# A change to a kernel

A Trainium2 kernel in Tile. Each change is traced through the code before it is run; then its result is given, and at the end why.

## The inputs

From the reference program:

~~~python
D_MODEL = 1024
BATCH = 1
SEQ = 512
DEPTH = 2
N_MIXERS = 2
N_SSD_LAYERS = (DEPTH + 1) // 2
N_HGRN_LAYERS = DEPTH // 2
SSD_EXPAND = 2
SSD_D_INNER = SSD_EXPAND * D_MODEL
SSD_HEAD_DIM = 64
SSD_N_HEADS = SSD_D_INNER // SSD_HEAD_DIM
SSD_N_GROUPS = 4
SSD_HEADS_PER_GROUP = SSD_N_HEADS // SSD_N_GROUPS
SSD_D_STATE = 128
SSD_CONV_WIDTH = 4
SSD_CHUNK = 128
SSD_BC_DIM = SSD_N_GROUPS * SSD_D_STATE
SSD_CONV_DIM = SSD_D_INNER + 2 * SSD_BC_DIM
SSD_IN_DIM = SSD_D_INNER + SSD_CONV_DIM + SSD_N_HEADS
HGRN_EXPAND = 128
HGRN_N_HEADS = D_MODEL // HGRN_EXPAND
HGRN_HEAD_V = D_MODEL // HGRN_N_HEADS
HGRN_CHUNK = 64
HGRN_IN_DIM = 4 * D_MODEL
D_FF = 4 * D_MODEL
PLE_DIM = 256
DEEPNORM_ALPHA = (2.0 * DEPTH) ** 0.25
DEEPNORM_BETA = (8.0 * DEPTH) ** -0.25
LN_EPS = 1e-5
RMS_EPS = 1e-5
kernel_name = "hybrid_ssd_hgrn2_deepnorm_trunk"
~~~

The reference program's inputs, by name, type and shape:

~~~text
x: float32 [1, 512, 1024]
p: float32 [2, 1, 512, 256]
ssd_w_in: float32 [1, 1024, 5152]
ssd_conv_w: float32 [1, 4, 3072]
ssd_conv_b: float32 [1, 3072]
ssd_dt_bias: float32 [1, 32]
ssd_a_log: float32 [1, 32]
ssd_d: float32 [1, 32]
ssd_norm_w: float32 [1, 2048]
ssd_w_out: float32 [1, 2048, 1024]
hgrn_w_in: float32 [1, 1024, 4096]
hgrn_lower_bounds: float32 [1, 1024]
hgrn_norm_w: float32 [1, 128]
hgrn_w_out: float32 [1, 1024, 1024]
ln_g: float32 [2, 2, 1024]
ln_b: float32 [2, 2, 1024]
mlp_w1: float32 [2, 1024, 4096]
mlp_w2: float32 [2, 4096, 1024]
ple_w_proj: float32 [2, 256, 1024]
ple_w_gate: float32 [2, 1024, 1024]
~~~

## The kernel

This version passes the check below. Parts that the changes do not touch are left out, as marked.

~~~python
from contextlib import ExitStack
import numpy as np
import concourse.bass as bass
from concourse import mybir
from concourse._compat import with_exitstack
F32 = mybir.dt.float32
F32R = mybir.dt.float32r
U8 = mybir.dt.uint8
AF = mybir.ActivationFunctionType
ALU = mybir.AluOpType
PSUM = bass.MemoryType.PSUM
P = 128
T = 512
NCH = 4
D = 1024
DI = 2048
NG = 4
FF = 4096
PLE = 256
ALPHA = 4.0 ** 0.25
EPS = 1e-5
LEAD = 100
RAWS = 3
FIRST = 1000
SOON = 40
TURN = 200
PERIODS = ("TTTTTTTT",) + 3 * ("TTQTQTQTQTQTQTQ",) + ("QQQQQQQ",)
SUMS = (150, 300, 300, 300)
JOBS = "q0 q1 v0 q2 q3 g0 q4 q5 v1 q6 q7 g1 o".split()
LEADIN = 6.0
GAPS = (6.0, 12.0, 9.0, 9.0), (11.0, 10.0, 10.0, 10.0), (12.0, 11.0, 11.0, 11.0), (10.0, 9.0, 5.0, 4.0), (4.0, 4.0, 5.0, 0.0)
CONSTS = dict(ident=P, triu=P, eps=1, convw=96, convb=24, dskip=16, snw=16, dtc=2, hlb=8, hnw=1)
@with_exitstack
def trunk(ctx: ExitStack, tc, a):
    nc = tc.nc
    pool = lambda name, bufs, **kw: ctx.enter_context(tc.tile_pool(name=name, bufs=bufs, **kw))
    cpool = pool("consts", 1)
    raws = pool("raws", RAWS)
    whip = pool("whip", 6)
    wlop = pool("wlop", 6)
    b8 = pool("b8", 9)
    accp = pool("accp", 1)
    w4 = pool("w4", 2)
    sm = pool("sm", 2)
    pad = pool("pad", 1)
    psj = pool("psj", 4, space=PSUM)
    pst = pool("pst", 1, space=PSUM)
    psy = pool("psy", 1, space=PSUM)
    psm = pool("psm", 1, space=PSUM)
    uid = [0]
    def nm(s):
        uid[0] += 1
        return f"{s}_{uid[0]}"
    def mk(p, shape, tag, dt=F32, **kw):
        return p.tile(list(shape), dt, tag=tag, name=nm(tag), **kw)
    def f32(t):
        return t.bitcast(F32)
    two = dict(cv=2, cm=2, cbm=2, pv=2)
    mlp = dict(r=8, blk=2, sg=2)
    bufs = dict(ssd=dict(two, xs=3, sz=3, btok=2, xdt=2, xw=2, ecs=2, ss=2), mlp0=mlp, hgrn=dict(qx=2, f=2, k=4, qo=2, qt=4, xc=2, gg=2, tot=4, sc=2, scd=2, btok=2), mlp1=mlp)
    phase = []
    def begin(name):
        if phase:
            phase[1].__exit__(None, None, None)
            phase.clear()
        phase.append(tc.tile_pool(name=name, bufs=1, reuse_waits="tile"))
        phase.append(phase[0].__enter__())
        phase.reverse()
        phase.append(bufs[name])
    def tmp(tag, shape, dt=F32):
        return mk(phase[0], shape, tag, dt, bufs=phase[2].get(tag, 1))
    def bank(p, tag):
        return mk(p, [P, T], tag)
    def bc(ap, axis, n):
        v = ap.unsqueeze(axis)
        shape = list(v.shape)
        shape[axis] = n
        return v.to_broadcast(shape)
    def unit(src, lead=LEAD):
        n = src.shape[1]
        with tc.high_priority(offset=lead):
            raw = mk(raws, [P, 1024], "raw")
            nc.sync.dma_start(raw[:, :n], src)
        return split(raw[:, :n], lead)
    def split(f, lead=LEAD):
        n = f.shape[1]
        with tc.high_priority(offset=lead):
            hi = mk(whip, [P, 1024], "whi", F32R)
            nc.scalar.copy(hi[:, :n], f)
            lo = mk(wlop, [P, 1024], "wlo", F32R)
            nc.vector.tensor_sub(lo[:, :n], f, f32(hi[:, :n]))
        return hi, lo
    def mm3(out, sh, sl, mh, ml, start, stop, **kw):
        nc.tensor.matmul(out, sh, mh, start=start, stop=False, **kw)
        nc.tensor.matmul(out, sh, ml, start=False, stop=False, **kw)
        nc.tensor.matmul(out, sl, mh, start=False, stop=stop, **kw)
    class Split:
        def __init__(self, n):
            self.hi = [mk(b8, [P, 4, T], "b8", F32R) for _ in range((n + 3) // 4)]
            self.lo = [mk(b8, [P, 4, T], "b8", F32R) for _ in range((n + 3) // 4)]
        def h(self, k, sl=slice(0, T)):
            return self.hi[k // 4][:, k % 4, sl]
        def l(self, k, sl=slice(0, T)):
            return self.lo[k // 4][:, k % 4, sl]
    def project(src, xs, ps, m=P, tok=slice(0, T)):
        hi, lo = src
        for k in range(8):
            c = slice(k * m, (k + 1) * m)
            mm3(ps[:m, tok], hi[:, c], lo[:, c], xs.h(k, tok), xs.l(k, tok), k == 0, k == 7)
    nc.gpsimd.memset(mk(pad, [P, 16], "pad"), 0.0)
    begin("ssd")
    acc = mk(accp, [P, NCH, D], "acc")
    zero = tmp("y", [P, P])
    with tc.high_priority(offset=FIRST + 100):
        nc.vector.memset(zero, 0.0)
        rest = bank(psm, "pm")
# ... lines 117 to 119 left out
    early = [(mk(whip, [P, 4, 256], "whi", F32R), mk(wlop, [P, 4, 256], "wlo", F32R)) for _ in range(2)]
    with tc.high_priority(offset=FIRST):
        slots = [acc[:, k, 0:768] for k in range(4)]
        slots += [mk(w4, [P, 2, T], "ab"[k % 2]).rearrange("p a t -> p (a t)")[:, 0:768] for k in range(4)]
        for k in range(8):
            nc.sync.dma_start(slots[k], a["xw"][k])
            if k == 3:
                dtw = mk(raws, [P, 1024], "raw")
                nc.sync.dma_start(dtw[:, :256], a["wdt"])
        for k in range(8):
            hi, lo = (v[:, k % 4, :] for v in early[k // 4])
            x, w = slots[k][:, 0:T], slots[k][:, T:768]
            nc.scalar.copy(x_s.h(k), x)
            if k == 0:
                nc.vector.tensor_copy(hi, w)
            else:
                nc.scalar.copy(hi, w)
            nc.vector.tensor_sub(lo, w, f32(hi))
            nc.vector.tensor_sub(x_s.l(k), x, f32(x_s.h(k)))
    cst = mk(cpool, [P, sum(CONSTS.values())], "cst")
    nc.sync.dma_start(cst, a["cst"])
    cols, at = {}, 0
    for name, n in CONSTS.items():
# ... lines 143 to 152 left out
    def ln_params(i):
        g = mk(w4, [P, D], "a")
        b = mk(w4, [P, D], "b")
        nc.sync.dma_start(g, a["ln"][2 * i : 2 * i + 1, :].to_broadcast([P, D]))
        nc.sync.dma_start(b, a["ln"][2 * i + 1 : 2 * i + 2, :].to_broadcast([P, D]))
        return g, b
    def layer_norm(c, gb, sums, junk):
# ... lines 160 to 182 left out
    def transpose_split(src, dst, c):
# ... lines 184 to 189 left out
        for q, pt in enumerate(pts):
            v = pt.rearrange("p (j t) -> p j t", j=4)
            h = dst.hi[q][:, :, sl]
            with tc.high_priority(offset=TURN):
                nc.scalar.copy(h, v)
                nc.vector.tensor_sub(dst.lo[q][:, :, sl], v, f32(h))
    def out_part(units, n, xs, c, h, first, scale, last=False, sums=None):
        sl = slice(c * P, (c + 1) * P)
        ps = bank(psj, "pj")
        for k in range(n):
            hi, lo = units[k // 2]
            ks = slice((k % 2) * 512, (k % 2 + 1) * 512)
            mm3(ps, xs.h(k, sl), xs.l(k, sl), hi[:, ks], lo[:, ks], k == 0, k == n - 1)
        d = acc[:, c, h * 512 : (h + 1) * 512]
        with tc.high_priority(offset=SOON if last else 0):
            if scale is not None:
                nc.vector.scalar_tensor_tensor(d, ps, scale[:, c : c + 1], d, ALU.mult, ALU.add)
            elif sums is not None:
                nc.vector.tensor_tensor_reduce(d, ps, d, 1.0, 0.0, ALU.add, ALU.add, sums[:, c, h : h + 1])
            elif first:
                nc.vector.scalar_tensor_tensor(d, d, ALPHA, ps, ALU.mult, ALU.add)
            else:
                nc.vector.tensor_add(d, ps, d)
    def out_project(w, xs, first, after=None, turned=None, sums=None, scale=None):
        if after is not None:
            units = [unit(w[i]) for i in range(4)]
            for c in range(NCH):
                for h in range(2):
                    out_part(units[2 * h : 2 * h + 2], 4, xs, c, h, first, scale, True, sums)
                after(c)
                turned(c)
        else:
            for h in range(2):
                units = [unit(w[2 * h + i]) for i in range(2)]
                for c in range(NCH):
                    out_part(units, 4, xs, c, h, first, scale)
    def norm(i, junk=lambda: tmp("sg", [P, T])):
        gb = ln_params(i)
        h_s = Split(8)
        sums = mk(sm, [P, NCH, 2], "lnsum") if i else None
        def chunk(c):
            with tc.high_priority(offset=SOON if c < 2 or i % 2 == 0 else 0):
                layer_norm(c, gb, sums, junk)
        return h_s, chunk, lambda c: transpose_split(acc[:, c, :], h_s, c), sums
    def half_blocks(blk, z0, z1, p):
        ks = slice(2 * p, 2 * p + 2)
        a11, a12, a21, a22 = z0[:, :, 256:], z1[:, :, 256:], z0[:, :, :256], z1[:, :, :256]
        def put(name, f):
            hi, lo = blk[name][:, 0, ks, :], blk[name][:, 1, ks, :]
            nc.scalar.copy(hi, f)
            nc.vector.tensor_sub(lo, f, f32(hi))
        put("a11", a11)
        put("a22", a22)
        nc.vector.tensor_add(a22, a21, a22)
        put("a12", a12)
        nc.vector.tensor_sub(a21, a11, a21)
        nc.vector.tensor_sub(a11, a22, a11)
        nc.vector.tensor_sub(a12, a12, a11)
        put("s2", a11)
        put("s3", a21)
        put("s1", a22)
        put("s4", a12)
    def weight_sums(w, lead):
        t = [[None, None] for _ in range(4)]
        def load(i, u, src):
            t[i][u] = tmp("r", [P, 1024])
            nc.sync.dma_start(t[i][u], src)
        with tc.high_priority(offset=lead):
            for u in range(2):
                load(0, u, w[0][1][u])
                load(2, u, w[1][1][u])
                nc.vector.tensor_sub(t[2][u], t[2][u], t[0][u])
                load(1, u, w[0][0][u])
                nc.vector.tensor_sub(t[0][u], t[0][u], t[1][u])
                nc.vector.tensor_add(t[1][u], t[2][u], t[1][u])
            for u in range(2):
                load(3, u, w[1][0][u])
                nc.vector.tensor_sub(t[3][u], t[3][u], t[1][u])
        return t
    def block_product(w, blk, lead, first, after=None, turns=None, sums=None):
        t1, t2, t3, t4 = weight_sums(w, lead)
        seen = set() if first else {(i, j) for i in range(2) for j in range(2)}
        banks = {}
        def product(x, f, name, start, i, j, turns=None):
            us = [split(v) if f in (t1, t2, t3, t4) else unit(v) for v in f]
            if start:
                banks[name] = [bank(psy, "py%d" % c) if name == "x" else bank(psj, "pj") for c in range(2)]
            t = blk[x]
            for c in range(2):
                ps = banks[name][c]
                sl = slice(c * P, (c + 1) * P)
                for k in range(4):
                    hi, lo = us[k // 2]
                    ks = slice((k % 2) * 512, (k % 2 + 1) * 512)
                    w_ = hi[:, ks], lo[:, ks]
                    mm3(ps, t[:, 0, k, sl], t[:, 1, k, sl], *w_, start and k == 0, k == 3, skip_group_check=True)
                    if turns and (c, k) == (0, 3):
                        turns()
                d = acc[:, 2 - 2 * i + c, j * 512 : (j + 1) * 512]
                with tc.high_priority(offset=SOON if after else 0):
                    if after and f in (w[1][0], t1, t4, w[1][1]):
                        nc.vector.tensor_tensor_reduce(
                            d, ps, d, 1.0, 0.0, ALU.add, ALU.add, sums[:, 2 - 2 * i + c, j : j + 1]
                        )
                    elif (i, j) in seen:
                        nc.vector.tensor_add(d, ps, d)
                    else:
                        nc.vector.scalar_tensor_tensor(d, d, ALPHA, ps, ALU.mult, ALU.add)
            seen.add((i, j))
        p1 = lambda: product("a11", w[0][0], "x", True, 0, 0)
        p2 = lambda: product("a12", w[1][0], "z", True, 0, 0)
        p6 = lambda: product("s2", t2, "x", False, 1, 0)
        p7 = lambda: product("s3", t3, "y", True, 1, 1)
        p5 = lambda: product("s1", t1, "x", False, 1, 1)
        p4 = lambda: product("a22", t4, "y", False, 1, 0)
        p3 = lambda: product("s4", w[1][1], "x", False, 0, 1, turns)
        for f in (p1, p7, p6, p4, p5, p2, p3) if after else (p1, p2, p6, p7, p5, p4, p3):
            f()
            if after and f is p5:
                after(0), after(1)
            if after and f is p3:
                after(2), after(3)
            yield
    def mlp_and_gate(layer, h_s, last):
        w1, w2 = a[f"w1_{layer}"], a[f"w2_{layer}"]
        blocks = {}
        def hidden(g):
            names = ("a11", "a12", "a22", "s1", "s2", "s3", "s4")
            blocks[g] = {
                n: tmp("blk", [P, 2, 4, 256], F32R) if n in ("s3", "s4") else mk(b8, [P, 2, 4, 256], "b8", F32R)
                for n in names
            }
            for p in range(2):
                tiles = [4 * (2 * g + r) + 2 * p + i for r in range(2) for i in range(2)]
                us = []
                if g == p == 0:
                    for m in tiles:
                        us.append((unit(w1[m]), bank(psj, "pj")))
                        project(us[-1][0], h_s, us[-1][1], tok=slice(0, 256))
                zs = []
                for r in range(2):
                    z = mk(w4, [P, 2, T], "ab"[r])
                    for i in range(2):
                        if us:
                            u, ps = us[2 * r + i]
                            project(u, h_s, ps, tok=slice(256, 512))
                        else:
                            ps = bank(psj, "pj")
                            project(unit(w1[tiles[2 * r + i]]), h_s, ps)
                        nc.scalar.activation(z[:, i], ps, AF.Relu)
                        if i == 1:
                            nc.scalar.activation(z, z, AF.Square)
                            zs.append(z)
                            if r == 1:
                                half_blocks(blocks[g], *zs, p)
                        yield
        for g, period in enumerate(PERIODS):
            if g < 4:
                tiles = hidden(g)
            if g > 0:
                if g == 4:
                    h_s, after, turned, sums = norm(2 * layer + 1)
                    p_s = (mk(w4, [P, 2, T], "a", F32R), mk(w4, [P, 2, T], "b", F32R))
                    praw = mk(raws, [P, 1024], "raw")
                    nc.sync.dma_start(praw, a[f"pT_{layer}"].rearrange("p k t -> p (k t)"))
                    praw = praw.rearrange("p (k t) -> p k t", k=2)
                    nc.scalar.copy(p_s[0], praw)
                    nc.vector.tensor_sub(p_s[1], praw, f32(p_s[0]))
                w = [[[w2[8 * g - 8 + 4 * i + 2 * j + u] for u in range(2)] for j in range(2)] for i in range(2)]
                products = block_product(w, blocks.pop(g - 1), SUMS[g - 1], g == 1, *((after, lambda: turned(0), sums) if g == 4 else ()))
            for op in period:
                next(tiles if op == "T" else products)
        x_n = None if last else Split(8)
        late = []
        def turn(h, c):
            sl = slice(c * P, (c + 1) * P)
            pt = bank(pst, "pt")
            for j in range(4):
                nc.tensor.transpose(pt[:, j * P : (j + 1) * P], acc[:, c, h * 512 + j * P : h * 512 + (j + 1) * P], ident)
            v = pt.rearrange("p (j t) -> p j t", j=4)
            hh = x_n.hi[h][:, :, sl]
            nc.scalar.copy(hh, v)
            nc.vector.tensor_sub(x_n.lo[h][:, :, sl], v, f32(hh))
        pps = {}
        def proj(c, pu):
            pp = pps[c] = bank(*((psj, "pj") if c > 1 and pps else (psy, "py%d" % (c % 2))))
            for k in range(2):
                ks = slice(k * 512, (k + 1) * 512)
                mm3(pp, p_s[0][:, k, c * P : (c + 1) * P], p_s[1][:, k, c * P : (c + 1) * P], pu[0][:, ks], pu[1][:, ks], k == 0, k == 1)
        for h in range(2):
            pu = unit(a[f"wp_{layer}"][h])
            gu = [unit(a[f"wg_{layer}"][4 * h + j]) for j in range(4)]
            for c in range(NCH):
                sl = slice(c * P, (c + 1) * P)
                if h == c == 0:
                    for i in range(NCH):
                        proj(i, pu)
                        if i == 1:
                            turned(1)
                if h == 1:
                    proj(c, pu)
                pp = pps.pop(c)
                pg = bank(psj, "pj")
                sg = tmp("sg", [P, T])
                parts = 2 if last and h == 1 and c == NCH - 1 else 1
                for i in range(parts):
                    n = 512 // parts
                    if i:
                        pg = bank(psj, "pj")
                    cs = slice(i * n, (i + 1) * n)
                    for k in range(8):
                        ks = slice((k % 2) * 512 + i * n, (k % 2) * 512 + (i + 1) * n)
                        mh, ml = gu[k // 2][0][:, ks], gu[k // 2][1][:, ks]
                        mm3(pg[:, cs], h_s.h(k, sl), h_s.l(k, sl), mh, ml, k == 0, k == 7)
                        if h == 0 and c < 2 and k == 2:
                            turned(c + 2)
                    nc.scalar.activation(sg[:, cs], pg[:, cs], AF.Sigmoid)
                    nc.vector.tensor_mul(sg[:, cs], pp[:, cs], sg[:, cs])
                    fs = slice(h * 512 + i * n, h * 512 + (i + 1) * n)
                    d = acc[:, c, fs]
                    nc.vector.tensor_add(d, sg[:, cs], d)
                    if last:
                        nc.sync.dma_start(a["out"][c * P : (c + 1) * P, fs], d)
                while late:
                    late.pop(0)()
                if not last:
                    late.append(lambda h=h, c=c: turn(h, c))
        return x_n, late
    ps = bank(psj, "pj")
    first = [bank(psy, "py0"), bank(psy, "py1")]
    for k in range(8):
        if k == 6:
            for i in range(8):
                for c in range(NCH):
                    nc.tensor.matmul(
                        ps[32 * c : 32 * c + 32, 0:P],
                        dtw[:, 32 * i : 32 * i + 32],
                        slots[i][:, c * P : (c + 1) * P],
                        start=i == 0,
                        stop=i == 7,
                        skip_group_check=True,
                    )
        parts = [tuple(v[:, k % 4, i * P : (i + 1) * P] for v in early[k // 4]) for i in range(2)]
        if k == 0:
            for out, (hi, lo) in zip(first, parts):
                nc.tensor.matmul(out, hi, x_s.h(0), start=True, stop=False)
            for out, (hi, lo) in zip(first, parts):
                nc.tensor.matmul(out, lo, x_s.h(0), start=False, stop=False)
            for out, (hi, lo) in zip(first, parts):
                nc.tensor.matmul(out, hi, x_s.l(0), start=False, stop=False)
        else:
            for out, (hi, lo) in zip(first, parts):
                mm3(out, hi, lo, x_s.h(k), x_s.l(k), False, k == 7)
    row = lambda tag: tmp(tag, [P, P])
    dtb, alog = dtc[:, 0:1], dtc[:, 1:2]
    pre = ps[:, 0:P]
    ab = row("xs")
    nc.scalar.activation(ab, pre, AF.Abs, bias=dtb)
    nc.scalar.activation(ab, ab, AF.Exp, scale=-1.0)
    vb = row("sz")
    nc.vector.tensor_scalar(vb, pre, dtb, 0.0, ALU.add, ALU.max)
    up = row("cv")
    nc.vector.tensor_scalar_add(up, ab, 1.0)
    r1 = row("cbm")
    nc.vector.scalar_tensor_tensor(r1, up, -1.0, ab, ALU.add, ALU.subtract)
    ru = row("cbm")
    nc.vector.reciprocal(ru, up)
    nc.vector.tensor_mul(r1, r1, ru)
    nc.scalar.activation(up, up, AF.Ln)
    nc.vector.tensor_sub(up, up, r1)
    dt = row("xdt")
    nc.vector.tensor_add(dt, vb, up)
    ea = mk(cpool, [P, 1], "ea")
    nc.scalar.activation(ea, alog, AF.Exp)
    da = row("xs")
    nc.vector.tensor_scalar(da, dt, ea, -1.0, ALU.mult, ALU.mult)
    cs = row("y")
    nc.vector.tensor_tensor_scan(cs, ones_l, da, 0.0, ALU.mult, ALU.add)
    csd = a["csd"]
    for c in range(NCH):
        nc.sync.dma_start(csd[:, c * P : (c + 1) * P], cs[32 * c : 32 * c + 32, :])
    wt = row("sz")
    nc.scalar.activation(wt, cs, AF.Exp, scale=-1.0, bias=cs[:, P - 1 : P])
    nc.vector.tensor_mul(wt, wt, dt)
    def dt_tail():
        pt = bank(psm, "pm")
        for i, src in enumerate((dt, wt, cs)):
            nc.tensor.transpose(pt[:, i * P : (i + 1) * P], src, ident)
        t = mk(cpool, [P, 3, NCH, 32], "toks")
        nc.vector.tensor_copy(t, pt[:, : 3 * P].rearrange("p (i c h) -> p i c h", i=3, c=NCH))
        return [t[:, i] for i in range(3)]
    def conv_silu(ps, i, out):
        cv = tmp("cv", [P, T])
        nc.scalar.activation(cv, ps, AF.Identity, scale=convw[:, i, 3:4], bias=convb[:, i : i + 1])
        for k in range(3):
            d = 3 - k
            nc.vector.scalar_tensor_tensor(cv[:, d:], ps[:, : T - d], convw[:, i, k : k + 1], cv[:, d:], ALU.mult, ALU.add)
        nc.scalar.activation(out, cv, AF.Silu)
    wssd = a["wssd"]
    def projected(i):
        if i < 2:
            return first[i]
        ps = bank(psj, "pj")
        project(unit(wssd[i - 2]), x_s, ps)
        return ps
    def bc_group(g):
        bcm = []
        for which in range(2):
            ps = projected(10 * g + which)
            t = tmp(("bm", "cm")[which], [P, T])
            conv_silu(ps, 16 + 4 * which + g, t)
            bcm.append(t)
        return bcm
    def bc_prep(bcm, pt, spare):
        bm, cm = bcm
        for c in range(3):
            nc.tensor.transpose(pt[:, c * P : (c + 1) * P], bm[:, c * P : (c + 1) * P], ident)
        btok = tmp("btok", [P, 3, P])
        nc.scalar.copy(btok, pt[:, : 3 * P].rearrange("p (c n) -> p c n", c=3))
        pc = bank(psy, spare)
        for c in range(NCH):
            sl = slice(c * P, (c + 1) * P)
            nc.tensor.matmul(pc[:, sl], bm[:, sl], cm[:, sl], start=True, stop=True)
        cbm = tmp("cbm", [P, T])
        nc.vector.tensor_mul(
            cbm.rearrange("p (c l) -> p c l", c=NCH), pc.rearrange("p (c l) -> p c l", c=NCH), bc(triu, 1, NCH)
        )
        return btok, cbm, cm
    toks = []
    prep, live, decay = {}, {}, {}
    def x_part(j):
        ps = projected(10 * (j // 4) + 2 + 2 * (j % 4))
        xs = tmp("xs", [P, T])
        conv_silu(ps, j, xs)
        live[j] = [xs]
    def z_part(j):
        ps = projected(10 * (j // 4) + 3 + 2 * (j % 4))
        sz = tmp("sz", [P, T])
        nc.scalar.activation(sz, ps, AF.Silu)
        live[j].append(sz)
    def load_decay(j):
        csb = mk(w4, [P, 2, T], "a")
        nc.sync.dma_start(csb, bass.AP(tensor=csd.tensor, offset=csd.offset + 2 * j * T, ap=[[0, P], [T, 2], [1, T]]))
        decay[j] = csb
    def turn_x(j, pt):
        dt_tok, w_tok, cs_tok = toks
        xs = live[j][0]
        for c in range(NCH):
            nc.tensor.transpose(pt[:, c * P : (c + 1) * P], xs[:, c * P : (c + 1) * P], ident)
        hs = slice(2 * j, 2 * j + 2)
        ptv = pt.rearrange("p (c h q) -> p c h q", c=NCH, h=2)
        xw = tmp("xw", [P, 3, 2, 64])
        nc.vector.tensor_mul(xw, ptv[:, 0:3], bc(w_tok[:, 0:3, hs], 3, 64))
        xdt = tmp("xdt", [P, NCH, 2, 64])
        nc.vector.tensor_mul(xdt, ptv, bc(dt_tok[:, :, hs], 3, 64))
        live[j] += [xw, xdt]
    def decays(j):
        dt_tok, w_tok, cs_tok = toks
        csb = decay.pop(j)
        btok, cbm, cm = prep[j // 4]
        cd = mk(sm, [P, 2, NCH], "cd")
        nc.scalar.activation(cd, csb.rearrange("p h (c l) -> p h c l", c=NCH)[:, :, :, P - 1], AF.Exp)
        m = mk(w4, [P, 2, T], "b")
        for r in range(2):
            for c in range(NCH):
# ... lines 555 to 564 left out
    def states(j):
# ... lines 566 to 573 left out
        stv = pst_[:, : 3 * P].rearrange("p (c h q) -> p c h q", c=3, h=2)
        with tc.high_priority(offset=LEAD + SOON):
            nc.vector.tensor_copy(pv[:, 0], stv[:, 0])
            for c in range(1, 3):
                nc.vector.tensor_mul(pv[:, c], pv[:, c - 1], bc(cd[:, :, c], 2, 64))
                nc.vector.tensor_add(pv[:, c], stv[:, c], pv[:, c])
        live[j].append(pv)
    def mixed(j):
        xs, sz, xw, xdt, cd, m, ecs, pv = live.pop(j)
        yd = bank(psy, "py%d" % (j % 2))
        for c in range(NCH):
            sl = slice(c * P, (c + 1) * P)
# ... lines 586 to 613 left out
    def rms_group(g, pr):
        for c in range(NCH):
            for r in range(0, P, 64):
                nc.tensor.matmul(
                    pr[r : r + 64, 64 * c : 64 * c + 64], ss[g][:, c * P + r : c * P + r + 64], ones_s, start=True, stop=True
                )
        ri = mk(sm, [P, NCH], "ri")
        nc.scalar.activation(ri, pr[:, : 64 * NCH].rearrange("p (c n) -> p c n", c=NCH)[:, :, 0], AF.Sqrt, bias=eps)
        nc.vector.reciprocal(ri, ri)
        return ri
    def pieces(g, ri):
        for h in range(2):
            units = [unit(a["wso"][4 * g + 2 * h + i]) for i in range(2)]
            for c in range(NCH):
                out_part(units, 4, ys[g], c, h, False, ri)
                yield
    outs = iter(())
    bcm = {}
    with tc.manual_schedule(engines={mybir.EngineType.PE}):
        for j in range(17):
            if j < 16:
# ... lines 635 to 641 left out
            if j == 4:
                nc.sync.dma_start(acc, a["x"])
                for c in range(NCH):
                    nc.vector.tensor_scalar(acc[:, c, :], acc[:, c, :], ALPHA, None, ALU.mult)
            if j == 1:
                z_part(1)
                prep[0] = bc_prep(bcm[0], bank(pst, "pt"), "py0")
                toks.extend(dt_tail())
                turn_x(0, bank(psy, "py1"))
                decays(0)
                continue
# ... lines 653 to 665 left out
            done = mixed(j - 2)
            if j % 4 == 2 and j > 2:
                outs = pieces(j // 4 - 1, rms_group(j // 4 - 1, bank(psy, "py1")))
            finish(j - 2, *done)
            if j < 16:
# ... lines 671 to 686 left out
    maskf = tmp("mf", [P, 32])
    nc.sync.dma_start(maskf, a["masks"][:, 0:32])
    masks = tmp("mu", [P, 112], U8)
    raw_masks = tmp("tot", [P, 256])
    nc.sync.dma_start(raw_masks[:, 0:112], a["masks"][:, 32:])
    nc.vector.tensor_copy(masks, raw_masks[:, 0:112])
    full = [tmp("sc", [P, NCH, P]) for _ in range(2)]
# ... lines 694 to 705 left out
    def gated(i, which, by_chunk=False):
        name = "vg"[which]
        pair = [mk(w4, [P, NCH, 256], "ab"[which]) for _ in range(2 - i)]
        if i:
            if which == 0:
                made["last"] = mk(b8, [P, 2, NCH, 256], "b8")
            pair.append(made["last"][:, which])
        ps = {}
        def part(c, j, un):
            if j == 0:
                ps[c] = bank(psj, "pj")
            sl = slice(c * P, (c + 1) * P)
            for k in range(2):
                hi, lo = (v[:, k * 512 : (k + 1) * 512] for v in un)
                mm3(ps[c], x_s.h(2 * j + k, sl), x_s.l(2 * j + k, sl), hi, lo, j == k == 0, j == 3 and k == 1)
                yield 0.68
            if j == 3:
                for t, half in zip(pair, (0, 256)):
                    nc.scalar.activation(t[:, c, :], ps[c][:, half : half + 256], AF.Silu if which else AF.Copy)
        source = lambda j: unit(a["whvg"][8 * i + 4 * which + j])
        if by_chunk:
            units = [source(j) for j in range(4)]
# ... lines 728 to 736 left out
    def qf(h):
        ps = []
        for w in range(2):
            hi, lo = unit(a["whq"][2 * h + w])
            ps.append(bank(psj, "pj"))
            for k in range(8):
                c = slice(k * P, (k + 1) * P)
                mm3(ps[w], hi[:, c], lo[:, c], x_s.h(k), x_s.l(k), k == 0, k == 7)
                yield 0.68
            if w == 0:
                q = tmp("qx", [P, 32, 40])
                nc.scalar.copy(
                    q[:, :, 0:16].rearrange("p n (r j) -> p n r j", r=4), ps[0].rearrange("p (n j r) -> p n r j", n=32, r=4)
                )
# ... lines 751 to 754 left out
        nc.scalar.activation(kk, ps[1], AF.Sigmoid, scale=-1.0)
        nc.scalar.activation(kk, kk, AF.Copy, scale=lbc[:, h : h + 1])
        made["q", h] = q, f, kk
    def out0():
        for h in range(2):
            units = [unit(a["who"][2 * h + i]) for i in range(2)]
            for c in range(NCH):
                sl = slice(c * P, (c + 1) * P)
                ps = bank(psj, "pj")
                for k in range(4):
                    hi, lo = units[k // 2]
                    ks = slice((k % 2) * 512, (k % 2 + 1) * 512)
                    mm3(ps, halves[0].h(k, sl), halves[0].l(k, sl), hi[:, ks], lo[:, ks], k == 0, k == 3)
                    yield 0.68
                d = acc[:, c, h * 512 : (h + 1) * 512]
                nc.vector.scalar_tensor_tensor(d, d, ALPHA, ps, ALU.mult, ALU.add)
    def background():
        values = gated(0, 0, True)
        for _ in range(8):
            yield next(values)
        for f in late:
            f()
        for job in JOBS:
            i = int(job[1:] or 0)
            if job == "v0":
                yield from values
                continue
            yield from out0() if job == "o" else qf(i) if job[0] == "q" else gated(i, "vg".index(job[0]))
# ... lines 783 to 785 left out
    def need(*key):
        while key not in made:
            next(bg)
        return made[key]
    def fill(n):
        credit[0] += n
        while credit[0] > 0:
            n = next(bg, None)
            if n is None:
                return
            credit[0] -= n
    vec = nc.vector
    R = range(2)
    def scores(n):
        q, f, kk = zip(*(need("q", 2 * n + r) for r in R))
        own = lambda: [bank(psy, "py%d" % r) for r in R]
        groups = lambda t: t.rearrange("p (n j r) -> p n r j", n=32, r=4)
        rj = lambda t, r: t.rearrange("p n (r j) -> p n r j", r=r)
# ... lines 804 to 810 left out
        def blocks(ps, base, n, moving):
            for r in R:
                for c in range(NCH):
                    for b in range(4):
                        ts = slice(128 * c + 32 * b, 128 * c + 32 * b + 32)
                        nc.tensor.matmul(
                            ps[r][32 * b : 32 * b + 32, base + n * c : base + n * c + n],
                            kk[r][:, ts],
                            moving(r, 4 * c + b),
                            start=True,
                            stop=True,
                        )
        def choose(view, at, psv):
            n = view.shape[3]
            m = masks[:, at : at + 8 * n].rearrange("p (g a b) -> p g a b", g=2, a=n)
            vec.copy_predicated(view, bc(m, 1, NCH), psv)
# ... lines 827 to 863 left out
        for r in R:
            out = qt[r].rearrange("p (n j u) -> p n j u", n=32, j=4)
            nc.scalar.copy(out[:, :, 0, :], q4[r][:, :, 0:4])
            vec.tensor_mul(out[:, :, 1, :], q4[r][:, :, 4:8], bc(tq[r][:, :, 0], 2, 4))
            vec.tensor_mul(
# ... lines 869 to 919 left out
        for r in R:
# ... lines 921 to 926 left out
            vec.tensor_mul(kv[:, :, 2, :], kv[:, :, 2, :], bc(t[:, :, 3], 2, 32))
            tot.append(tots[r][:, 176:180])
            vec.tensor_mul(tot[r], t[:, :, 0], g[:, :, 0])
        for r in R:
# ... lines 931 to 933 left out
        for r in R:
            for b in range(3):
                to = slice(32 * b, 32 * b + 32)
                nc.scalar.copy(full[r][to, :, 32 * b + 32 :], pc[r][tile(r, b), :, 32 * b + 32 :])
        made["tail", n] = kk, qt, tot, small
        yield
    def tail(n):
# ... lines 941 to 945 left out
        for r in R:
            for c in range(3):
                nc.tensor.transpose(pt[r][:, c * P : (c + 1) * P], kk[r][:, c * P : (c + 1) * P], ident)
            nc.scalar.copy(kt[r], pt[r][:, : 3 * P].rearrange("p (c k) -> p c k", c=3))
        for r in R:
            for b in range(4):
                to = slice(32 * b, 32 * b + 32)
                nc.scalar.copy(full[r][to, :, to], small[r][to])
        yield
        v, sg = need("v", n), need("g", n)
        pss = spare()
        sv = [tmp("xc", [P, 3, P]) for r in R]
        for r in R:
            for c in range(3):
                nc.tensor.matmul(
                    pss[r][:, c * P : (c + 1) * P], kt[r][:, c, :], v[:, c, r * P : (r + 1) * P], start=True, stop=True
                )
            nc.scalar.copy(sv[r][:, 0], pss[r][:, 0:P])
            for c in range(1, 3):
                vec.scalar_tensor_tensor(
# ... lines 966 to 986 left out
        for r in R:
            vs = slice(r * P, (r + 1) * P)
            for c in range(NCH):
                vec.scalar_tensor_tensor(
                    o[r][:, c, :], po[r][:, c * P : (c + 1) * P], ri[:, r, c : c + 1], sg[:, c, vs], ALU.mult, ALU.mult
                )
        yield
        pt = spare()
        for r in R:
            i = (2 * n + r) % 4
            for c in range(NCH):
                nc.tensor.transpose(pt[r][:, c * P : (c + 1) * P], o[r][:, c, :], ident)
            nc.scalar.activation(s.h(i), pt[r], AF.Copy, scale=hnw[:, 0:1])
            vec.scalar_tensor_tensor(s.l(i), pt[r], hnw[:, 0:1], f32(s.h(i)), ALU.mult, ALU.subtract)
        yield
    halves = []
    with tc.manual_schedule(engines={mybir.EngineType.PE}):
        need("q", 1)
        old = iter(())
        for n, gaps in enumerate(GAPS):
            new = iter(())
            if n < 4:
                if n % 2 == 0:
                    halves.append(Split(4))
                new = scores(n)
                next(new)
            if n == 0:
                fill(LEADIN)
            for i, amount in enumerate(gaps):
                next(old, None)
                next(new, None)
                fill(amount)
            old = tail(n) if n < 4 else None
        for _ in bg:
            pass
    h_s, *after = norm(2, lambda: tmp("qo", [P, 32, 28]).rearrange("p a b -> p (a b)")[:, :T])
    out_project(a["who"][4:8], halves[1], False, *after)
    begin("mlp1")
    mlp_and_gate(1, h_s, True)
    phase[1].__exit__(None, None, None)
def _masks():
    s = np.arange(P)[:, None] % 32
    n, j, r = np.unravel_index(np.arange(32), (2, 4, 4))
    by_r = np.lexsort((j, r, n)).reshape(2, 16)
    out = [s == l for l in by_r]
    for back in range(1, 4):
        for l in by_r:
            l = l[4 * back :]
            out.append(s == l - back)
    for back in range(1, 4):
        for g in range(2):
            l = 16 * g + np.arange(4 * back, 16)
            out.append(s // 4 == l // 4 - back)
    out.append((s < 16) & (np.arange(16) >= 0))
    return np.concatenate(out, axis=1).astype(np.float32)
def _tiles_m(w):
    k, m = w.shape
    return np.ascontiguousarray(w.reshape(k // P, P, m // P, P).transpose(2, 1, 0, 3)).reshape(m // P, P, k)
def _tiles_g(w):
    k = w.shape[0]
    v = w.reshape(k // 512, 2, 2, P, 2, 512).transpose(0, 4, 1, 3, 2, 5)
    return np.ascontiguousarray(v).reshape(k // 128, P, D)
def _tiles_h(w):
    k = w.shape[0]
    v = w.reshape(k // 256, 2, P, 2, 512).transpose(3, 0, 2, 1, 4)
    return np.ascontiguousarray(v).reshape(k // 128, P, D)
def _cols(v):
    return np.ascontiguousarray(v.reshape(-1, P).T)
def _rows(v):
    return np.ascontiguousarray(v.reshape(-1, P, v.shape[1]).transpose(1, 0, 2))
def kernel(**inputs):
    import concourse.bacc as _bacc
    import concourse.tile as _tile
    from concourse.bass_utils import run_bass_kernel_spmd as _run
    g = {k: np.asarray(v) for k, v in inputs.items()}
    f = np.float32
    x = g["x"][0]
    w = g["ssd_w_in"][0]
    wz, wx, wbc, wdt = w[:, :DI], w[:, DI : 2 * DI], w[:, 2 * DI : 2 * DI + D], w[:, 2 * DI + D :]
    tz, tx, tbc = _tiles_m(wz), _tiles_m(wx), _tiles_m(wbc)
    order = []
    for i in range(4):
        order += [tbc[i], tbc[4 + i]]
        for j in range(4 * i, 4 * i + 4):
            order += [tx[j], tz[j]]
    early = np.concatenate([_rows(x.T)] + [t.reshape(P, 8, P) for t in order[:2]], axis=2)
    wh = g["hgrn_w_in"][0]
    hq, hf, hv, hg = (wh[:, i * D : (i + 1) * D] for i in range(4))
    tq, tf = _tiles_m(hq), _tiles_m(hf)
    cw = g["ssd_conv_w"][0]
    dtc = np.tile(np.stack([g["ssd_dt_bias"][0], g["ssd_a_log"][0]], axis=1), (4, 1))
    consts = {
        "ident": np.eye(P, dtype=f),
        "triu": np.triu(np.ones((P, P), f)),
        "eps": np.full((P, 1), EPS, f),
        "convw": np.ascontiguousarray(cw.T.reshape(24, P, 4).transpose(1, 0, 2)).reshape(P, 96),
        "convb": _cols(g["ssd_conv_b"][0]),
        "dskip": _cols(np.repeat(g["ssd_d"][0], 64)),
        "snw": _cols(g["ssd_norm_w"][0]),
        "dtc": dtc,
        "hlb": _cols(g["hgrn_lower_bounds"][0]),
        "hnw": g["hgrn_norm_w"][0].reshape(P, 1),
    }
    lng, lnb = g["ln_g"].reshape(4, D), g["ln_b"].reshape(4, D)
    arrays = {
        "x": np.ascontiguousarray(x.reshape(NCH, P, D).transpose(1, 0, 2)),
        "xw": early.transpose(1, 0, 2),
        "wdt": np.ascontiguousarray(wdt.reshape(8, P, 32).transpose(1, 0, 2)).reshape(P, 256),
        "wssd": np.stack(order[2:]),
        "wso": _tiles_g(g["ssd_w_out"][0]),
        "whq": np.stack([t[h] for h in range(8) for t in (tq, tf)]),
        "whvg": np.concatenate([_tiles_h(t)[4 * i : 4 * i + 4] for i in range(2) for t in (hv, hg)]),
        "who": _tiles_g(g["hgrn_w_out"][0]),
        "cst": np.concatenate([consts[n] for n in CONSTS], axis=1),
        "masks": _masks(),
        "ln": np.stack([v[i] for i in range(4) for v in (lng, lnb)]),
    }
    for i in range(2):
        arrays[f"w1_{i}"] = _tiles_m(g["mlp_w1"][i])
        arrays[f"w2_{i}"] = _tiles_g(g["mlp_w2"][i])
        arrays[f"wp_{i}"] = _tiles_h(g["ple_w_proj"][i])
        arrays[f"wg_{i}"] = _tiles_h(g["ple_w_gate"][i])
        arrays[f"pT_{i}"] = _rows(g["p"][i, 0].T)
    nc = _bacc.Bacc("TRN2", target_bir_lowering=False, num_devices=1, dynamic_dma_scratch_size=1024)
    feeds, args = {}, {}
    for name, v in arrays.items():
        v = np.ascontiguousarray(v)
        feeds[f"in_{name}"] = v
        args[name] = nc.dram_tensor(f"in_{name}", v.shape, mybir.dt.from_np(v.dtype), kind="ExternalInput").ap()
    args["csd"] = nc.dram_tensor("csd", (32, T), F32).ap()
    args["out"] = nc.dram_tensor("out_0", (T, D), F32, kind="ExternalOutput").ap()
    with _tile.TileContext(nc) as tc:
        trunk(tc, args)
    r = _run(nc, [feeds], core_ids=[0])
    return r.results[0]["out_0"].reshape(1, T, D)
~~~

## The check

Each version is built for the chip and then run in the instruction-level simulator with its race detector on. The run must end, and the outputs must be finite and agree with the reference within bounds. A version can fail by a data race, a semaphore race, a deadlock, NaN or inf, wrong values, a read of memory that it has not written, or a refusal by the build. The simulator fills memory that was never written with NaN and refuses most reads of bytes that still belong to an earlier tile. Tile gives a tile its slot at its first write; tiles of one tag take their slots in the order in which the code first writes them, while other ready work may be reordered; a deadlock over slots is found when the kernel is built.

## Change 1, to the kernel above

~~~diff
--- before.py
+++ after.py
@@ -310,9 +310,29 @@
             if after and f is p3:
                 after(2), after(3)
             yield
+    def embed(layer):
+        with tc.high_priority(offset=2 * LEAD):
+            p_s = (mk(w4, [P, 2, T], "a", F32R), mk(w4, [P, 2, T], "b", F32R))
+            praw = mk(raws, [P, 1024], "raw")
+            nc.sync.dma_start(praw, a[f"pT_{layer}"].rearrange("p k t -> p (k t)"))
+            praw = praw.rearrange("p (k t) -> p k t", k=2)
+            nc.scalar.copy(p_s[0], praw)
+            nc.vector.tensor_sub(p_s[1], praw, f32(p_s[0]))
+        for h in range(2):
+            pu = unit(a[f"wp_{layer}"][h], 2 * LEAD)
+            out = tmp("blk", [P, NCH, T])
+            for c in range(NCH):
+                pp = bank(psj, "pj")
+                for k in range(2):
+                    ks = slice(k * 512, (k + 1) * 512)
+                    cs = slice(c * P, (c + 1) * P)
+                    mm3(pp, p_s[0][:, k, cs], p_s[1][:, k, cs], pu[0][:, ks], pu[1][:, ks], k == 0, k == 1)
+                nc.scalar.copy(out[:, c], pp)
+            nc.sync.dma_start(a["ple"][layer, h], out.rearrange("p c t -> p (c t)"))
     def mlp_and_gate(layer, h_s, last):
         w1, w2 = a[f"w1_{layer}"], a[f"w2_{layer}"]
         blocks = {}
+        embed(layer)
         def hidden(g):
             names = ("a11", "a12", "a22", "s1", "s2", "s3", "s4")
             blocks[g] = {
@@ -323,15 +343,15 @@
                 tiles = [4 * (2 * g + r) + 2 * p + i for r in range(2) for i in range(2)]
                 us = []
                 if g == p == 0:
-                    for m in tiles:
+                    for m in tiles[:2]:
                         us.append((unit(w1[m]), bank(psj, "pj")))
                         project(us[-1][0], h_s, us[-1][1], tok=slice(0, 256))
                 zs = []
                 for r in range(2):
                     z = mk(w4, [P, 2, T], "ab"[r])
                     for i in range(2):
-                        if us:
-                            u, ps = us[2 * r + i]
+                        if us and r == 0:
+                            u, ps = us[i]
                             project(u, h_s, ps, tok=slice(256, 512))
                         else:
                             ps = bank(psj, "pj")
@@ -349,12 +369,6 @@
             if g > 0:
                 if g == 4:
                     h_s, after, turned, sums = norm(2 * layer + 1)
-                    p_s = (mk(w4, [P, 2, T], "a", F32R), mk(w4, [P, 2, T], "b", F32R))
-                    praw = mk(raws, [P, 1024], "raw")
-                    nc.sync.dma_start(praw, a[f"pT_{layer}"].rearrange("p k t -> p (k t)"))
-                    praw = praw.rearrange("p (k t) -> p k t", k=2)
-                    nc.scalar.copy(p_s[0], praw)
-                    nc.vector.tensor_sub(p_s[1], praw, f32(p_s[0]))
                 w = [[[w2[8 * g - 8 + 4 * i + 2 * j + u] for u in range(2)] for j in range(2)] for i in range(2)]
                 products = block_product(w, blocks.pop(g - 1), SUMS[g - 1], g == 1, *((after, lambda: turned(0), sums) if g == 4 else ()))
             for op in period:
@@ -370,25 +384,14 @@
             hh = x_n.hi[h][:, :, sl]
             nc.scalar.copy(hh, v)
             nc.vector.tensor_sub(x_n.lo[h][:, :, sl], v, f32(hh))
-        pps = {}
-        def proj(c, pu):
-            pp = pps[c] = bank(*((psj, "pj") if c > 1 and pps else (psy, "py%d" % (c % 2))))
-            for k in range(2):
-                ks = slice(k * 512, (k + 1) * 512)
-                mm3(pp, p_s[0][:, k, c * P : (c + 1) * P], p_s[1][:, k, c * P : (c + 1) * P], pu[0][:, ks], pu[1][:, ks], k == 0, k == 1)
+        pp = []
+        for c in range(NCH):
+            pp.append(tmp("r", [P, 2, T]))
+            nc.sync.dma_start(pp[c], a["ple"][layer, :, :, c * T : (c + 1) * T].rearrange("h p t -> p h t"))
         for h in range(2):
-            pu = unit(a[f"wp_{layer}"][h])
             gu = [unit(a[f"wg_{layer}"][4 * h + j]) for j in range(4)]
             for c in range(NCH):
                 sl = slice(c * P, (c + 1) * P)
-                if h == c == 0:
-                    for i in range(NCH):
-                        proj(i, pu)
-                        if i == 1:
-                            turned(1)
-                if h == 1:
-                    proj(c, pu)
-                pp = pps.pop(c)
                 pg = bank(psj, "pj")
                 sg = tmp("sg", [P, T])
                 parts = 2 if last and h == 1 and c == NCH - 1 else 1
@@ -401,10 +404,10 @@
                         ks = slice((k % 2) * 512 + i * n, (k % 2) * 512 + (i + 1) * n)
                         mh, ml = gu[k // 2][0][:, ks], gu[k // 2][1][:, ks]
                         mm3(pg[:, cs], h_s.h(k, sl), h_s.l(k, sl), mh, ml, k == 0, k == 7)
-                        if h == 0 and c < 2 and k == 2:
-                            turned(c + 2)
+                        if h == 0 and c < 3 and k == 4:
+                            turned(c + 1)
                     nc.scalar.activation(sg[:, cs], pg[:, cs], AF.Sigmoid)
-                    nc.vector.tensor_mul(sg[:, cs], pp[:, cs], sg[:, cs])
+                    nc.vector.tensor_mul(sg[:, cs], pp[c][:, h, cs], sg[:, cs])
                     fs = slice(h * 512 + i * n, h * 512 + (i + 1) * n)
                     d = acc[:, c, fs]
                     nc.vector.tensor_add(d, sg[:, cs], d)
@@ -1113,6 +1116,7 @@
         v = np.ascontiguousarray(v)
         feeds[f"in_{name}"] = v
         args[name] = nc.dram_tensor(f"in_{name}", v.shape, mybir.dt.from_np(v.dtype), kind="ExternalInput").ap()
+    args["ple"] = nc.dram_tensor("ple", (2, 2, P, NCH * T), F32).ap()
     args["csd"] = nc.dram_tensor("csd", (32, T), F32).ap()
     args["out"] = nc.dram_tensor("out_0", (T, D), F32, kind="ExternalOutput").ap()
     with _tile.TileContext(nc) as tc:
~~~

### Trace

1. Hunks in the diff's order.
 - New `embed(layer)`: takes `w4` tags "a" and "b" for `p_s`, one `raws` slot, two `unit` loads, two "blk" tiles `[P, NCH, T]`, eight `psj` banks, and two DMA stores to `a["ple"]`. It is called at the top of `mlp_and_gate`.
 - `hidden`: the half-token start now covers `tiles[:2]` only, and the second half uses `us[i]` for `r == 0`.
 - At `g == 4`, the load and split of `p_s` are removed.
 - Gate: `proj` and its `psy`/`psj` banks are removed. Four "r" tiles `[P, 2, T]` are loaded from `a["ple"]`, and `tensor_mul` reads `pp[c][:, h, cs]`.
 - `turned` moves to `h == 0 and c < 3 and k == 4` with argument `c + 1`.
 - A DRAM tensor `ple` of shape `(2, 2, P, 2048)` is declared.

2. Values through `embed`. `pT_` gives `[P, 2, 512]`, flattened to the 1024 columns of `praw`. The split writes `p_s[0]`, and `p_s[1]` takes the remainder. For h=0, c=0 the product uses `p_s[0][:, k, 0:128]` and `pu[0][:, 0:512]` then `512:1024`; start falls at k=0 and stop at k=1. The removed `proj` had the same operands. The result, 128 tokens by 512 features, goes to `out[:, c]`. At h=1, c=3, `out[:, 3]` covers columns 1536:2048. All of `out` is written before the store, whose source flattens to `[P, 2048]`, the shape of `a["ple"][layer, h]`.

3. Values back. `a["ple"][layer, :, :, c*T:(c+1)*T]` has shape (2, 128, 512) and is rearranged to `p h t`, matching `pp[c]`. For c=2 it reads columns 1024:1536 of both h, which are what `out[:, 2]` held. `pp[c][:, h, cs]` is then tokens of chunk c, features of half h. In the last chunk of layer 1, `parts` is 2 and `cs` is 0:256 then 256:512, with `fs` shifted equally. The values agree.

4. Is the DRAM round trip ordered? The store and the load both issue on `nc.sync`, and the Trainium skill's DMA page says that neither queue nor engine order makes a later DMA see an earlier one's writes; only the completion wait does. Tile creates that wait from its access history. The code already depends on this for DRAM: `nc.sync.dma_start(csd[...], cs[...])` is followed by `load_decay`, which reads `csd` back through a hand-made pattern into `csb`, with no explicit wait. `ple` is declared in the same form as `csd` and accessed by plain slices of one tensor, so the four loads depend on both stores of their layer. The two layers use disjoint regions.

5. Tag sizes. "blk" was `[P, 2, 4, 256]`, 8192 bytes per partition; `[P, 4, 512]` in F32 is also 8192. "r" was `[P, 1024]`, 4096 bytes; `[P, 2, 512]` is 4096. Buffer counts stay 2 and 8, and no tag is new. SBUF space does not grow. PSUM tags are unchanged.

6. Can "blk" block? First writes are out0, out1, then s3 and s4 of group 0. s3 waits for the store of out0, which needs four `scalar.copy` evacuations from `psj`. Those need only `p_s` and `pu`. Neither depends on s3. Later groups wait on products as they did. No cycle.

7. Can `w4` block? With two slots per tag, the order for layer 0 is the layer-norm pair, `p_s`, then z. In layer 1, the "a" sequence ends with the value tiles of `gated`, then the pair of `norm(2)`, `p_s`, z. The first z now waits until either the layer-norm tile or `p_s` of its tag has released a slot. z is written after `project(u, h_s, ps, tok=slice(256, 512))`, which already needs tokens of chunks 2 and 3, hence every layer norm of that pass. The second z of that tag waits for `p_s`, released by the eight `embed` products. `p_s` itself waits for older value tiles, whose readers precede `norm(2)`'s output. Nothing that frees a slot waits for z. At `g == 4` the tags now carry one tile fewer each.

8. `psj`, `whip`, `raws`. With four banks, `embed` uses one per chunk, each freed by a copy on ScalarE. Then `us` holds two banks rather than four, and the `r == 1` projections allocate one at a time. In layer 1, `out_project` holds four weight units of six; `pu` for h=0 and h=1 take the remaining two, and the w1 units wait for releases by earlier matmuls. `raws` slots are freed once split. The priority 200 moves ready work earlier but does not reorder first writes within a tag. The chains point backward only.

9. Group start in `hidden`. `tiles[:2]` are r=0, i=0 and 1, so `us[i]` is the right unit. The r=1 tiles call `project` on all 512 tokens. The second `start` at tokens 256:512 clears the bank's written bits but not its data, and the first half has already finished accumulating; it is not accumulated again. The yields remain eight per group, so `PERIODS` still matches.

10. "r" in the gate. `weight_sums` of group 4 takes all eight slots; the four `pp` loads wait for releases among t1 to t4. The order p1, p7, p6, p4, p5, p2, p3 splits all of t1 to t4 by p5. These releases do not need the gate. The four tiles are then held through h=1, and no further "r" tile is requested in that phase.

11. The moved `turned` calls. Is each chunk of `h_s` written before its first read? `turned(0)` runs through `turns` in p3. At c=0, k=4 `turned(1)` is issued, ahead of c=1; at c=1 `turned(2)`; at c=2 `turned(3)`. After c=3 none is called. Each precedes `d = acc[:, c, fs]` being updated for its own chunk, so the transpose sees the layer-norm output. `after(2), after(3)` come after p3, before the gate. The body of `transpose_split` is partly omitted, so its banks are not printed. Its previous calls also fell inside an open `pg` accumulation, at k == 2.

12. Legality. `nc.scalar.copy(out[:, c], pp)` reads PSUM into SBUF. `tensor_mul` now has two SBUF inputs, both starting at partition 0, so it is not the cross-quadrant case the Trainium skill's VectorE page warns of. Both stores leave SBUF and both sides put 128 partitions outermost. The matmul operands remain F32R written by split copies. Removing the `psy` banks takes away only their own waits; no reader of `pps` or the old `p_s` remains.

13. Phase pools. `embed` calls `tmp` inside `mlp_and_gate`, so layer 1 comes after `begin("mlp1")`; the layer-0 `begin` is among omitted lines. "blk" tiles were already the first or nearly first writes of that phase, with waits carried by the pool.

14. Forecast. No certain or schedule-dependent fault has been found. The riskiest access is the read of `a["ple"]` at the gate; it closes on Tile's DRAM dependency, which the `csd` store and `load_decay` already need. The next risk is slot order in "a"/"b" and "r", where every wait traced leads back to earlier work. The version is expected to pass.

Verdict before the run: it passes the check (chance of passing: 83 in 100).

### Result

The version passed the check.

## Why change 1 passed

A near version deadlocked:

~~~text
DeadlockException: Deadlock detected!
Tile raw_989_5890 (needed by I-5891, InstDMACopy from kernel.py::83) is waiting for a slot of tag 'raw' of pool 'raws' (bufs=3); all of that tag's slots are held by raw_978_5844, raw_981_5850, raw_986_5884.
Tile r_937_5628 (needed by I-5629, InstDMACopy from kernel.py::256) is waiting for a slot of tag 'r' of pool 'mlp0' (bufs=8); all of that tag's slots are held by r_928_5606, r_929_5608, r_930_5610, r_931_5612, r_932_5614, r_934_5619, r_935_5623, r_936_5625.
If the tiles on a line above must be live at the same time, raise bufs= for their tag or give some of them another tag.
  line 1123, in kernel: with _tile.TileContext(nc) as tc:
~~~

From that version to this one:

~~~diff
--- before.py
+++ after.py
@@ -370,9 +370,4 @@
                 if g == 4:
                     h_s, after, turned, sums = norm(2 * layer + 1)
-                    pp = []
-                    for c in range(NCH):
-                        pp.append(tmp("r", [P, 2, T]))
-                        with tc.high_priority(offset=LEAD):
-                            nc.sync.dma_start(pp[c], a["ple"][layer, :, :, c * T : (c + 1) * T].rearrange("h p t -> p h t"))
                 w = [[[w2[8 * g - 8 + 4 * i + 2 * j + u] for u in range(2)] for j in range(2)] for i in range(2)]
                 products = block_product(w, blocks.pop(g - 1), SUMS[g - 1], g == 1, *((after, lambda: turned(0), sums) if g == 4 else ()))
@@ -390,4 +385,8 @@
             nc.scalar.copy(hh, v)
             nc.vector.tensor_sub(x_n.lo[h][:, :, sl], v, f32(hh))
+        pp = []
+        for c in range(NCH):
+            pp.append(tmp("r", [P, 2, T]))
+            nc.sync.dma_start(pp[c], a["ple"][layer, :, :, c * T : (c + 1) * T].rearrange("h p t -> p h t"))
         for h in range(2):
             gu = [unit(a[f"wg_{layer}"][4 * h + j]) for j in range(4)]
~~~

The fragile place is the tag "r", which has `r=8` slots. `weight_sums` first-writes eight tiles there. The four `pp` tiles keep their slots until `nc.vector.tensor_mul(sg[:, cs], pp[c][:, h, cs], sg[:, cs])` in the gate. In this version they are allocated after the loop over `PERIODS`. By then every t1 to t4 has its reader in code order, and none of those readers needs the gate.

The near version allocated `pp` at `g == 4`, before the products. The consecutive names r_928 to r_931 are very likely the four `pp` tiles. They hold four slots until a gate that follows all products.

Counting loads in `weight_sums`, r_937 is likely t[1][1]. It is waiting while r_932, r_934, r_935 and r_936 (t[0][0], t[1][0], t[0][1], t[2][1]) hold the other four. The missing r_933, t[2][0], could be freed by p7's first `split`. The reads that would free r_935 and r_936 include `tensor_sub` and `tensor_add` with t[1][1], so they need r_937 itself. The blocked `raw` tile is likely a consequence.

The rule comes from the message and the stated slot rule: a slot returns only after its tile's readers, and tiles of a tag are taken in code order.

On a chip. No chip run of this version is shown, and a pass in the simulator leaves that open.

The trace in hindsight. The forecast was right, and step 10 decided it: eight "r" slots go to `weight_sums`, and the `pp` loads wait on readers that do not need the gate. Step 11 is partly false: "Its previous calls also fell inside an open `pg` accumulation, at k == 2". Only turned(2) and turned(3) did; turned(1) followed `proj(1)`, outside any `pg` group, and turned(0) came through `turns`. The same step leans on the partly omitted `transpose_split`; the pass settles its bank use in the simulator. The pass also settles the slot chains of "a", "b", "blk", "raw" and "psj" that steps 6 to 8 argued, and the ordering of the `ple` round trip in step 4, which was inferred from `csd`.

To carry over. When tiles that live long are put on a tag shared with a group that fills all its slots, check that they are first written after that group in code order, and that no reader freeing the group waits on them.
